# A change to a kernel

A Trainium2 kernel in raw Bass. Each change is traced through the code before it is run; then its result is given, and at the end why.

## The inputs

From the reference program:

~~~python
D_MODEL = 1024
BATCH = 1
SEQ = 256
DEPTH = 2
EXPAND = 2
WIDTH = EXPAND * D_MODEL
HEAD_DIM = 128
A_HEADS = WIDTH // HEAD_DIM
B_HEADS = WIDTH // HEAD_DIM
N_A = DEPTH // 2
N_B = DEPTH - N_A
CHUNK = 64
Q_BLOCK = 128
EPS = 1e-6
HEAD_DIM_2 = 64
A_HEADS_2 = 8
A_KV_HEADS = 2
A_WIDTH = A_HEADS_2 * HEAD_DIM_2
A_KV_WIDTH = A_KV_HEADS * HEAD_DIM_2
IDX_HEADS = 4
IDX_DIM = 64
IDX_SCALE = (IDX_HEADS * IDX_DIM) ** -0.5
TOPK_MAX = 256
POOL_WINDOWS = (2, 4, 8, 16)
POOL_GROUP = 128
POOL_WIDTH = POOL_GROUP * len(POOL_WINDOWS)
EVEN_MIX_WIDTH = A_WIDTH + POOL_WIDTH
EVEN_IN_COLS = A_WIDTH + 2 * A_KV_WIDTH + IDX_HEADS * IDX_DIM + IDX_DIM + IDX_HEADS + POOL_WIDTH
C_HEADS = 16
C_WIDTH = C_HEADS * HEAD_DIM_2
D_FF = -(-8 * D_MODEL // (3 * 256)) * 256
N_EVEN = (DEPTH + 1) // 2
N_ODD = DEPTH // 2
_drawn_inputs = setup_inputs
def setup_inputs(seed=0):
    out = dict(first_inputs(seed))
    for name, value in second_inputs(seed + 1).items():
        if name != "x":
            out[name + "_2"] = value
    return out
def setup_inputs(seed=0):
    import zlib
    import numpy as np
    out = dict(_drawn_inputs(seed))
    spreads = {}
    factors = {'norm_g': 4.352,
     'a_onorm_g': 6.526,
     'kv_mod_b': 7.15,
     'kv_norm_g': 8.0,
     'kv_fb': 3.01,
     'k_norm_g': 8.0,
     'b_q_norm_g': 8.0,
     'ev_q_norm_g_2': 5.831,
     'ev_k_norm_g_2': 8.0,
     'norm_ffn_g_2': 5.614,
     'ev_pool_scale_2': 5.528}
    for name, (base, spread) in spreads.items():
        noise = np.random.default_rng([zlib.crc32(name.encode()), seed]).standard_normal(out[name].shape)
        drawn = base * np.exp(spread * noise) if base else spread * noise
        out[name] = __import__('jax').numpy.asarray(drawn.astype(out[name].dtype))
    for name, factor in factors.items():
        out[name] = (out[name] * factor).astype(out[name].dtype)
    return out
~~~

## The kernel

This version passes the check below. Parts that the changes do not touch are left out, as marked.

~~~python
from contextlib import ExitStack
import numpy as np
import concourse.bass as bass
from concourse import mybir
from concourse.alu_op_type import AluOpType as ALU
ACT = mybir.ActivationFunctionType
F32 = mybir.dt.float32
F32R = mybir.dt.float32r
I32 = mybir.dt.int32
X = mybir.AxisListType.X
P = 128
D = 1024
T = 256
NT = T // P
KD = D // P
W = 2048
HA = W // P
CHUNK = 64
NC = T // CHUNK
HALF = 512
# ... lines 21 to 30 left out
LOW = -3e38
NRAW = 3
PIECE = 2048
NSPLIT = 4
PART = PIECE // 2
ARRAY = 4096
S3 = P + T
Q0, Q1 = slice(0, P), slice(P, S3)
# ... lines 39 to 41 left out
def weight_pieces():
    pieces = [("mod", m, q) for m in range(4) for q in range(2)]
    mods = [(m, q) for m in range(4, 14) for q in range(2)]
    for n in range(32):
        pieces.append(("a_in", n))
# ... lines 47 to 58 stand in the diff
    pieces += [("ev_out", n) for n in range(4)]
    def ffn(layer):
        order = []
# ... lines 62 to 71 left out
def units():
    out = []
    def add(stage, engines):
        out.extend((stage, e) for e in engines)
# ... lines 76 to 78 left out
    add("a_q", "v" * 8)
    add("a_g", "a" * 8)
    add("norm1", "aaaa")
# ... lines 82 to 89 stand in the diff
    add("ev_v", "a")
    add("ev_q", "vv")
    add("ev_u", "aa")
# ... lines 93 to 102 left out
def build(nc, a, const, mask, out):
    PIECES = weight_pieces()
    AT = {t: n for n, t in enumerate(PIECES)}
    UNITS = units()
    FIRST = {}
    for n, (s, _) in enumerate(UNITS):
        FIRST.setdefault(s, n)
    with ExitStack() as ctx:
# ... lines 111 to 115 left out
        w_hi = sb("w_hi", [P, NSPLIT * PART], F32R)
        w_lo = sb("w_lo", [P, NSPLIT * PART], F32R)
        with nc.sbuf_tensor("act_f32", [P, 2, 16 * T], F32) as act_f32:
            pass
        act_hi = sb("act_hi", [P, 16, T], F32R)
        act_lo = sb("act_lo", [P, 16, T], F32R)
        f_parts = sb("f_parts", [48, T], F32R)
        f_pick = sb("f_pick", [48, HA], F32R)
        big = sb("big", [P, 5, ARRAY])
# ... lines 125 to 131 left out
        work = sb("work", [P, 3584])
        ident, ones, ones64 = cst[:, 0:128], cst[:, 128:256], cst[:, 256:384]
        neg_after, neg_ones = cst[:, 384:512], cst[:, 512:640]
        causal = cst[:, 640:1024]
# ... lines 136 to 140 left out
        SELF, KV = 0, KD
# ... lines 142 to 156 left out
        q_gain = small[:, 108:109]
        ev_q_gain = small[:, 109:110]
        eps_t = small[:, 110:111]
        row_max, row_neg = small[:, 112:116], small[:, 116:120]
        row_sum, row_inv = small[:, 120:124], small[:, 124:128]
# ... lines 162 to 164 left out
        cnt, rest = small[:, 208:209], small[:, 209:210]
        mod_tmp = small[:, 210:214]
        forget_b = small[0:HA, 214:215]
# ... lines 168 to 175 stand in the diff
        mod_summed = sem("mod_piece_summed")
        h_hi, h_lo, h_used = sem("h_hi_written"), sem("h_lo_written"), sem("keys_h_read")
        self_hi, self_lo = sem("self_h_hi_written"), sem("self_h_lo_written")
# ... lines 179 to 183 left out
        unit_ready = sem("unit_ready")
        unit_free = {"a": sem("unit_read_by_act"), "v": sem("unit_read_by_dve")}
        mod_cols, mod_read = sem("mod_cols_ready"), sem("mod_cols_read")
# ... lines 187 to 189 left out
        def before(engine, u):
            return sum(1 for _, e in UNITS[:u + 1] if e == engine)
# ... lines 192 to 202 left out
        for n, piece in enumerate(PIECES):
# ... lines 204 to 210 left out
            elif kind == "forget":
                src = by_k(slot(n)[:, 0:KD * HA]).rearrange("p k (a n) -> p k a n", a=1)
                add_half(n, src.to_broadcast([P, KD, 8, HA]), lambda v: v.rearrange("p (k a n) -> p k a n", k=KD, a=8))
            elif kind == "ev_small":
                w = by_k(slot(n)[:, 0:KD * 68])
                src = w[:, :, 0:HD2].rearrange("p k (a n) -> p k a n", a=1)
                add_half(n, src.to_broadcast([P, KD, 2, HD2]), lambda v: v.rearrange("p (k a n) -> p k a n", k=KD, a=2))
                add_half(n, w[:, :, 64:68], lambda v: by_k(v[:, 0:KD * 4]))
            elif kind == "ev_kv":
                w = by_k(slot(n))
                for g in range(2):
                    src = w[:, :, g * HD2:(g + 1) * HD2].rearrange("p k (a n) -> p k a n", a=1)
# ... lines 223 to 239 left out
        def half_flat(tensor, s):
            place = HALVES[s][1]
            return tensor[:, place * PART:(place + 1) * PART]
        def previous_in(s):
            return next((r for r in range(s - 1, -1, -1) if HALVES[r][1] == HALVES[s][1]), None)
        def wait_read(eng, stage, i):
            u = FIRST[stage] + i
            eng.wait_ge(unit_free[UNITS[u][1]], before(UNITS[u][1], u))
        half_use = {}
        unit_half = {}
# ... lines 250 to 261 left out
        S = {}
        def st(name):
            if name not in S:
                S[name] = sem(name)
            return S[name]
# ... lines 267 to 325 left out
        o_full = work[:, 3072:3584].rearrange("p (b t) -> p b t", b=2)
        h_full = work[:, 2560:3584].rearrange("p (b n) -> p b n", b=2)
        h_self = big[:, 4, NT * D:].rearrange("p (k t) -> p k t", k=KD)
        kN, v2_rows, qN, silu_g2 = grid(0), big[:, 1, :].rearrange("p (t n) -> p t n", t=NT), grid(2), grid(3)
        h_sq = work[:, 0:1024].rearrange("p (b n) -> p b n", b=2)
# ... lines 331 to 339 stand in the diff
        evki = big[:, 0, 2048:2304]
        evv = big[:, 0, 2304:2560].rearrange("p (t d) -> p t d", t=2)
        PAD = 16
        u_pad = big[:, 1, 0:4 * (PAD + T)].rearrange("p (g t) -> p g t", g=4)
        run_a = big[:, 1, 1088:1088 + PAD + T]
# ... lines 345 to 369 left out
        def vector_rows(eng, vecs, rows, sem_):
            r = 0
            for name, n in vecs:
                src = a[name]
                if len(src.shape) == 2:
                    src = src.rearrange("a b -> (a b)")
                eng.dma_start(rows[r:r + n, :], src.rearrange("(r c) -> r c", c=P)).then_inc(sem_, 16)
                r += n
        @block.gpsimd
        def _(pool):
# ... lines 380 to 392 left out
            def split_output(i, full, done, freed, chunk):
                pool.wait_ge(done, i + 1)
                pool.tensor_copy(act_hi[:, chunk, :], full).then_inc(st("out_hi"), 1)
                outs[0] += 1
                pool.wait_ge(st("out_hi"), outs[0])
                pool.tensor_tensor(act_lo[:, chunk, :], full, act_hi[:, chunk, :].bitcast(F32), ALU.subtract)\
                    .then_inc(freed, 1)
# ... lines 400 to 404 left out
            for u in range(4):
                pair = slice(2 * u, 2 * u + 2)
                wait_read(pool, "norm1", u)
                pool.tensor_copy(act_hi[:, pair, :], h_self[:, pair, :]).then_inc(self_hi, 1)
                pool.wait_ge(self_hi, u + 1)
                pool.tensor_tensor(act_lo[:, pair, :], h_self[:, pair, :], act_hi[:, pair, :].bitcast(F32),
                                   ALU.subtract).then_inc(self_lo, 1)
            for h in range(HA):
                split_output(h, o_full[:, h % 2, :], st("fx_out"), st("fx_split"), h)
            def link(ins):
                then("pool", pool, ins)
            chain["pool"] = 1
            pool.wait_ge(st("fx_out"), HA)
            pool.memset(u_pad[:, :, 0:PAD], 0.0)
            pool.memset(run_a[:, 0:PAD], 0.0)
            link(pool.memset(run_b[:, 0:PAD], 0.0))
            for g in range(4):
                wait_read(pool, "ev_u", g // 2)
                u = u_pad[:, g, :]
                src, dst, spare = u, run_a, run_b
                step = 1
                for _ in range(g + 1):
                    link(pool.tensor_tensor(dst[:, PAD:], src[:, PAD:], src[:, PAD - step:PAD + T - step], ALU.add))
                    src, dst, spare = dst, spare, dst
# ... lines 429 to 450 left out
        def _(pe):
            unit = [0]
            def open_unit(stage):
                u = unit[0]
                assert UNITS[u][0] == stage, (u, UNITS[u], stage)
                if u >= 4:
                    pe.wait_ge(unit_free[UNITS[u - 4][1]], before(UNITS[u - 4][1], u - 4))
                unit[0] += 1
                return unit_bank(u)
            halves_used, y_count, half = [0], [0], [0]
            def used(s, ins=None):
                if ins is None:
                    half_use[s] = (unit_ready, unit[0])
                else:
                    halves_used[0] += 1
                    ins.then_inc(pe_used, 1)
                    half_use[s] = (pe_used, halves_used[0])
            def next_half(kind):
                s = half[0]
                assert PIECES[HALVES[s][0]][0] == kind, (PIECES[HALVES[s][0]], kind)
                half[0] += 1
                pe.wait_ge(hi_done, s + 1)
                return s
            def wait_lo(s):
                pe.wait_ge(lo_done, s + 1)
            def close_unit(ins, s):
                ins.then_inc(unit_ready, 1)
                unit_half[unit[0] - 1] = s
            def features(dst, s, base, fresh=None):
                wh, wl = by_k(half_flat(w_hi, s)), by_k(half_flat(w_lo, s))
                if fresh is not None:
                    if fresh < 2:
                        lo_sem, count = h_lo, 4 * fresh
                    else:
                        lo_sem, count = unit_free["v"], before("v", FIRST[f"norm{fresh}"]) - 1
# ... lines 486 to 492 left out
                    for k in range(KD):
                        if k % 2 == 0:
                            pe.wait_ge(lo_sem, count + k // 2 + 1)
# ... lines 496 to 504 left out
            def project_features(stage, kind, base, fresh=None):
                bank = open_unit(stage)
                s = next_half(kind)
                used(s, features(bank[:, 0:T], s, base, fresh))
                s = next_half(kind)
                close_unit(features(bank[:, T:2 * T], s, base), s)
                used(s)
            def project_tokens(stage, kind, base):
                banks = [open_unit(stage) for _ in range(NT)]
                for piece in range(2):
# ... lines 515 to 518 left out
                    wh = by_k(w_hi[:, place * PART:(place + 2) * PART])
                    wl = by_k(w_lo[:, place * PART:(place + 2) * PART])
                    out_cols = slice(piece * T, (piece + 1) * T)
                    for t in range(NT):
                        dst, tok = banks[t][:, out_cols], slice(t * P, (t + 1) * P)
# ... lines 524 to 530 left out
                        if piece == 1:
                            ins.then_inc(unit_ready, 1)
                            unit_half[unit[0] - 2 + t] = s2
                    if piece == 0:
                        used(s, ins)
                        half_use[s2] = half_use[s]
                    else:
                        used(s)
                        used(s2)
# ... lines 540 to 546 stand in the diff
                for group in ([[p] for p in parts] if last else [parts]):
                    for dst, tok, cols_ in group:
                        pe.matmul(dst, act_hi[:, chunk, tok], wh[:, cols_], start=first, stop=False)
                        pe.matmul(dst, act_lo[:, chunk, tok], wh[:, cols_], start=False, stop=False)
                    if not last:
                        wait_lo(s)
                    for dst, tok, cols_ in group:
                        ins = pe.matmul(dst, act_hi[:, chunk, tok], wl[:, cols_], start=False, stop=last)
                        if last:
                            ins.then_inc(y_ready, 1)
                if last:
                    y_count[0] += 4
                    half_use[s] = (y_ready, y_count[0])
# ... lines 560 to 565 stand in the diff
                        ready(k)
                    out_half(kind, base + k, k == 0, k == chunks - 1)
            def norm(j):
                first = unit[0]
                banks = [open_unit(f"norm{j}") for _ in range(4)]
                for t in range(NT):
                    for k in range(KD):
# ... lines 573 to 576 left out
                        if t == NT - 1 and k % 2 == 1:
                            ins.then_inc(unit_ready, 1)
                            unit_half[first + k // 2] = half[0] - 1
            def mod_columns(m):
                if m >= 2:
                    pe.wait_ge(mod_read, m - 1)
                bank = ps[:, 6 + m % 2, :]
                pe.wait_ge(mod_summed, 2 * (m + 1))
                if m in (4, 5, 14, 15):
                    ins = pe.matmul(bank, ones, acc[:, m % 2, :], start=True, stop=True)
                else:
                    for c in range(4):
                        ins = pe.matmul(bank[:, c:c + 1], acc[:, m % 2, c * P:(c + 1) * P], ones[:, 0:1],
                                        start=True, stop=True)
                ins.then_inc(mod_cols, 1)
            pe.wait_ge(c_in, 16)
            pe.wait_ge(ident_in, 16)
            pe.transpose(ps[:, 5, 0:KD], c_row, ident[0:KD, 0:KD]).then_inc(c_turned, 1)
# ... lines 595 to 597 left out
            mod_columns(0)
            mod_columns(1)
            mod_columns(2)
            mod_columns(3)
            norm(0)
# ... lines 603 to 609 stand in the diff
                    project_features(("a_f", "", "a_q", "a_g")[n // 8], "a_in", SELF, 0 if n == 0 else None)
                elif n % 2 == 1:
                    project_tokens("a_i", "a_in", SELF)
                for m in mod_end.get(("a_in", n), ()):
                    mod_columns(m)
                if n == 4:
                    pe.wait_ge(rows_b_in, 16 * (len(VEC_B) + 4))
                    pe.transpose(ps[:, 4, P:2 * P], vec_rows[1], ident).then_inc(rows_turned, 1)
# ... lines 618 to 663 left out
            pe.wait_ge(unit_free["a"], before("a", unit[0] - 1))
            pe.wait_ge(unit_free["v"], before("v", unit[0] - 1))
            pe.wait_ge(mod_read, 14)
# ... lines 667 to 677 left out
                    square_sums(i - 3)
            pe.wait_ge(st("o_used"), HA)
            out_project("a_out", HA, 0, lambda k: pe.wait_ge(st("ot_split"), k + 1))
# ... lines 681 to 695 stand in the diff
                    head_square_sums(ones, 7)
            bank = open_unit("forget")
            s = next_half("forget")
# ... lines 699 to 710 stand in the diff
                        if i >= 2:
                            pe.wait_ge(st(pre + "_max"), i - 1)
                        logits(i, ps[:, 4 + i % 2, :]).then_inc(st(pre + "_logits"), 1)
                    if 2 <= i < heads + 2:
                        h = i - 2
                        pe.wait_ge(st(pre + "_prob"), h + 1)
                        if h >= 2:
                            pe.wait_ge(st(pre + "_tcopied"), h - 1)
                        for b in range(3):
                            ins = pe.transpose(ps[:, 6 + h % 2, b * P:(b + 1) * P], prob[:, h % 3, b * P:(b + 1) * P], ident)
                        ins.then_inc(st(pre + "_turned"), 1)
                    if i >= 3:
# ... lines 723 to 754 stand in the diff
            bank = open_unit("ev_i")
            s = next_half("ev_small")
            used(s, features(bank[:, 0:T], s, SELF))
            s = next_half("ev_small")
            wh, wl = (by_k(half_flat(w, s)[:, 0:KD * 4]) for w in (w_hi, w_lo))
            wait_lo(s)
            for t in range(NT):
                dst, tok = bank[:, T + 4 * t:T + 4 * t + 4], slice(t * P, (t + 1) * P)
# ... lines 763 to 784 left out
            wh, wl = by_k(half_flat(w_hi, s)), by_k(half_flat(w_lo, s))
            wait_lo(s)
            for t in range(NT):
                dst, tok = bank[:, t * P:(t + 1) * P], slice(t * P, (t + 1) * P)
# ... lines 789 to 922 left out
        def _(act):
            def link(ins):
                then("act", act, ins)
            split = [0]
            def advance(upto):
                while split[0] <= min(upto, len(HALVES) - 1):
                    s = split[0]
                    n = HALVES[s][0]
                    wait_loaded(act, n)
                    for r in (s, s + 1) if isinstance(HALVES[s][3], tuple) and HALVES[s][3][1] == 0 else (s,):
                        if previous_in(r) is not None:
                            act.wait_ge(*half_use[previous_in(r)])
                    act.activation(half_view(w_hi, s), HALVES[s][2], ACT.Copy).then_inc(hi_done, 1)
                    split[0] += 1
# ... lines 937 to 1011 left out
            for u in range(8):
                bank = unit_of("a_g", u)
                if u == 0:
                    act.wait_ge(st("kin_ready"), 2 * HA)
                act.activation(silu_g[:, 2 * u:2 * u + 2, :], bank.rearrange("p (h t) -> p h t", h=2), ACT.Silu)\
                    .then_inc(unit_free["a"], 1)
            ln_exp_tables()
            advance(unit_half[FIRST["a_g"] + 7] + NSPLIT)
            def o_scale(h):
# ... lines 1021 to 1023 left out
                link(act.activation(o_r[:, h % 2, :], ps[:, 2 + h % 2, T:2 * T], ACT.Ln,
                                    scale=1.0 / P, bias=eps_t))
                act.activation(o_r[:, h % 2, :], o_r[:, h % 2, :], ACT.Exp, scale=-0.5).then_inc(st("orstd_ready"), 1)
            for i in range(HA + 4):
                if i < HA:
# ... lines 1029 to 1031 left out
                    act.activation(kst_sb[:, i % 2, :, :], ps[:, 6 + i % 2, 0:T].rearrange(
                        "p (t k) -> p t k", t=2), ACT.Copy).then_inc(st("kst_copied"), 1)
# ... lines 1034 to 1043 left out
            for u in range(4):
                act.wait_ge(h_used, u + 1)
                scaled(h_self[:, 2 * u, :], 1, 2 * u, scale1, shift1)
                scaled(h_self[:, 2 * u + 1, :], 1, 2 * u + 1, scale1, shift1).then_inc(unit_free["a"], 1)
            count = [0]
            normed_units = [("k", i) for i in range(8)] + [("q", i) for i in range(8)] + [
                ("ev_k", 0), ("ev_q", 0), ("ev_q", 1)]
            def square_unit(stage, i):
                n = count[0]
                bank = unit_of(stage, i)
                if n >= 2:
                    act.wait_ge(st("hssq_ready"), n - 1)
                act.activation(h_sq[:, n % 2, :], bank, ACT.Square).then_inc(st("hsq_ready"), 1)
                count[0] += 1
            def scale_unit(n, size):
# ... lines 1059 to 1065 stand in the diff
                if i >= 1:
                    scale_unit(i - 1, P)
            for u in range(8):
                bank = unit_of("v", u)
                act.activation(v2_rows[:, u % 2, (u // 2) * HALF:(u // 2 + 1) * HALF], bank, ACT.Copy)\
                    .then_inc(unit_free["a"], 1)
                if u == 1:
                    scale_unit(7, P)
            bank = unit_of("forget", 0)
            act.wait_ge(fb_in, 16)
            act.wait_ge(st("f_min"), 1)
# ... lines 1077 to 1087 stand in the diff
                    .then_inc(unit_free["a"], 1)
            def softmax_heads(pre, heads):
                for i in range(heads + 2):
                    if i < heads:
                        act.wait_ge(st(pre + "_max"), i + 1)
                        if i >= 3:
                            act.wait_ge(st(pre + "_turned"), i - 2)
                        for t, q in enumerate((Q0, Q1)):
                            c = 2 * (i % 2) + t
                            ins = act.activation(prob[:, i % 3, q], lg[:, i % 2, q], ACT.Exp,
                                                 bias=row_neg[:, c:c + 1], accum_out=row_sum[:, c:c + 1])
                            if t == 1:
                                ins.then_inc(st(pre + "_exp"), 1)
                    if i >= 2:
                        h = i - 2
                        act.wait_ge(st(pre + "_turned"), h + 1)
                        if h >= 2:
                            act.wait_ge(st(pre + "_o"), h - 1)
# ... lines 1106 to 1113 stand in the diff
            act.activation(evqi, bank.rearrange("p (c t) -> p c t", c=2), ACT.Copy).then_inc(unit_free["a"], 1)
            bank = unit_of("ev_i", 1)
            act.activation(evki, bank[:, 0:T], ACT.Copy)
            act.activation(w_idx, bank[:, T:T + 8], ACT.Copy, scale=float((HIDX * HD2) ** -0.5))\
                .then_inc(unit_free["a"], 1)
            for h in range(HIDX):
# ... lines 1120 to 1122 left out
                act.activation(relu_s[:, h % 2, :], ps[:, 4 + h, 0:S3], ACT.Relu).then_inc(st("ev_relu"), 1)
            square_unit("ev_k", 0)
            bank = unit_of("ev_v", 0)
            act.activation(evv, bank[:, 0:T].rearrange("p (t d) -> p t d", t=2), ACT.Copy).then_inc(unit_free["a"], 1)
# ... lines 1127 to 1130 left out
            for u in range(2):
                bank = unit_of("ev_u", u)
                act.activation(u_pad[:, 2 * u:2 * u + 2, PAD:], bank.rearrange("p (g t) -> p g t", g=2), ACT.Copy)\
                    .then_inc(unit_free["a"], 1)
# ... lines 1135 to 1149 left out
            for u in range(4):
                bank = unit_of("od_q", u)
                act.activation(odq[:, 2 * u:2 * u + 2, :], bank.rearrange("p (h t) -> p h t", h=2), ACT.Copy,
                               scale=float(HD2 ** -0.5)).then_inc(unit_free["a"], 1)
            for u in (0, 2):
                bank = unit_of("od_v", u)
                act.activation(odv[:, 0, (u // 2) * HALF:(u // 2 + 1) * HALF], bank, ACT.Copy)\
                    .then_inc(unit_free["a"], 1)
# ... lines 1158 to 1177 left out
        def _(dve):
            def link(ins):
                then("dve", dve, ins)
            split, piece_at = [0], [8]
            def advance(upto):
                while split[0] <= min(upto, len(HALVES) - 1):
                    s = split[0]
                    while piece_at[0] < HALVES[s][0]:
                        piece = PIECES[piece_at[0]]
                        piece_at[0] += 1
                        if piece[0] == "mod":
                            mod_sum(piece[1], piece[2])
                            if piece[2] == 1 and piece[1] not in (4, 14):
                                mod_take(piece[1] - 1)
                    dve.wait_ge(hi_done, s + 1)
                    dve.tensor_tensor(half_view(w_lo, s), HALVES[s][2], half_view(w_hi, s).bitcast(F32),
                                      ALU.subtract).then_inc(lo_done, 1)
                    split[0] += 1
            def unit_of(stage, i):
                u = FIRST[stage] + i
                advance(unit_half[u] + NSPLIT - 1)
                dve.wait_ge(unit_ready, u + 1)
                return unit_bank(u)
            def normalize(j):
                for t in range(NT):
                    dve.wait_ge(rstd_done, 2 * j + t + 1)
                    for n in range(2):
                        sl = slice(n * HALF, (n + 1) * HALF)
                        dve.tensor_scalar(xn[:, t, sl], x[:, t, sl], rstd[:, t:t + 1], None, ALU.mult).then_inc(xn_done, 1)
            def norm(j, base, scale, shift):
                if j > 0:
                    normalize(j)
                for u in range(4):
# ... lines 1211 to 1214 left out
                    if shift is None:
# ... lines 1216 to 1220 left out
                        ins.then_inc(unit_free["v"], 1)
# ... lines 1222 to 1229 left out
                    dve.tensor_tensor(act_lo[:, base + 2 * u:base + 2 * u + 2, :],
                                      h_full[:, b, :].rearrange("p (k t) -> p k t", k=2),
                                      act_hi[:, base + 2 * u:base + 2 * u + 2, :].bitcast(F32),
                                      ALU.subtract).then_inc(h_lo, 1)
                    dve.wait_ge(h_lo, lo_n)
            def add_y(j, gated_):
                for t in range(NT):
# ... lines 1237 to 1243 stand in the diff
                        dve.tensor_tensor(x[:, t, sl], x[:, t, sl], src, ALU.add).then_inc(x_done, 1)
            mb = col["mod_b"]
            dest = {0: (shift0, 0, mb, 0, None), 1: (shift0, 4, mb, 4, None),
# ... lines 1247 to 1269 left out
            def mod_take(m):
                dve.wait_ge(mod_cols, m + 1)
                bank = ps[:, 6 + m % 2, :]
                if m in (4, 5, 14, 15):
                    dve.wait_ge(gate_b_in, 16 if m < 14 else 32)
                    sl = slice((m % 2) * HALF, (m % 2 + 1) * HALF)
                    dve.tensor_tensor(gate[:, sl], gate[:, sl], bank, ALU.add).then_inc(mod_read, 1)
                    return
                dst, c, bias, b, gain = dest[m]
                if gain is None:
                    dve.tensor_tensor(dst[:, c:c + 4], bank[:, 0:4], bias[:, b:b + 4], ALU.add).then_inc(mod_read, 1)
                else:
                    link(dve.scalar_tensor_tensor(out=mod_tmp, in0=bank[:, 0:4], scalar=1.0, in1=bias[:, b:b + 4],
                                                  op0=ALU.add, op1=ALU.add))
                    dve.tensor_tensor(dst[:, c:c + 4], mod_tmp, gain, ALU.mult).then_inc(mod_read, 1)
                dve.wait_ge(mod_read, m + 1)
# ... lines 1286 to 1341 left out
            for u in range(8):
# ... lines 1343 to 1346 left out
                dve.tensor_tensor(q_dec[:, sl, :], bank.rearrange("p (h t) -> p h t", h=2), q_dec[:, sl, :], ALU.mult)\
                    .then_inc(unit_free["v"], 1)
            advance(unit_half[FIRST["a_g"] + 7] + NSPLIT - 1)
            mod_take(13)
            dve.wait_ge(unit_free["a"], before("a", FIRST["a_g"] + 7))
            def o_out(h):
# ... lines 1353 to 1355 left out
                dve.scalar_tensor_tensor(out=o_tmp, in0=ps[:, 2 + h % 2, 0:T], scalar=col["a_onorm_g"][:, h:h + 1],
                                         in1=o_r[:, h % 2, :], op0=ALU.mult, op1=ALU.mult).then_inc(st("o_used"), 1)
# ... lines 1358 to 1360 left out
                dve.tensor_tensor(o_full[:, h % 2, :], o_tmp, silu_g[:, h, :], ALU.mult).then_inc(st("ot_ready"), 1)
# ... lines 1362 to 1383 left out
                    ins.then_inc(st("state_saved"), 1)
            advance(first_half[AT[("kv", 0)]] + 1)
            add_y(0, True)
# ... lines 1387 to 1393 stand in the diff
                dve.wait_ge(st("hrstd_ready"), n + 1)
                dve.scalar_tensor_tensor(out=dst, in0=bank.rearrange("p (h t) -> p h t", h=2), scalar=gain,
                                         in1=h_r[:, n % 2, :].rearrange("p (h t) -> p h t", h=2),
                                         op0=ALU.mult, op1=ALU.mult).then_inc(unit_free["v"], 1)
# ... lines 1398 to 1401 left out
            dve.tensor_scalar(f_b, bank[0:HA, 0:T], forget_b, 0.0, ALU.add, ALU.min).then_inc(st("f_min"), 1)
            dve.wait_ge(st("f_ln"), 1)
            link(dve.tensor_tensor(f_b, f_a, f_b, ALU.subtract))
            dve.nop().then_inc(unit_free["v"], 1)
            dve.tensor_copy(f_pick[0:32, :], ident[0:32, 0:HA])
            dve.tensor_copy(f_pick[32:48, :], ident[32:48, 32:48])
            dve.memset(f_parts[0:32, :].bitcast(F32), 0.0)
            link(dve.tensor_tensor_scan(neg_f, f_b, f_b, 0.0, ALU.add, ALU.max))
# ... lines 1410 to 1419 stand in the diff
                    if i < heads:
                        dve.wait_ge(st(pre + "_logits"), i + 1)
                        if i >= 2:
                            dve.wait_ge(st(pre + "_exp"), i - 1)
                        c = 2 * (i % 2)
                        for t, q in enumerate((Q0, Q1)):
                            ins = dve.tensor_tensor_reduce(out=lg[:, i % 2, q], in0=ps[:, 4 + i % 2, q], in1=bias[:, q],
                                                           scale=1.0, scalar=LOW, op0=ALU.add, op1=ALU.max,
                                                           accum_out=row_max[:, c + t:c + t + 1])
                        link(ins)
                        dve.tensor_scalar(row_neg[:, c:c + 2], row_max[:, c:c + 2], -1.0, None, ALU.mult)\
                            .then_inc(st(pre + "_max"), 1)
                    if 1 <= i < heads + 1:
                        h = i - 1
                        c = 2 * (h % 2)
                        dve.wait_ge(st(pre + "_exp"), h + 1)
                        link(dve.reciprocal(row_inv[:, c:c + 2], row_sum[:, c:c + 2]))
                        for t, q in enumerate((Q0, Q1)):
                            ins = dve.tensor_scalar(prob[:, h % 3, q], prob[:, h % 3, q], row_inv[:, c + t:c + t + 1],
                                                    None, ALU.mult)
                        ins.then_inc(st(pre + "_prob"), 1)
                    if i >= 4:
                        output(i - 4)
            def fox_out(h):
# ... lines 1444 to 1452 stand in the diff
            e = unit_half[FIRST["ev_i"] + 1] + NSPLIT
            advance(e - 1)
            wait_read(dve, "ev_i", 1)
# ... lines 1456 to 1467 left out
            def choose(q, n, ahead):
                src = score[:, q]
                for r in range(TOPK // 8):
# ... lines 1471 to 1473 left out
                    if r < TOPK // 8 - 1:
                        link(dve.match_replace(out=cut[:, 0:n], in_to_replace=top8, in_values=src, imm_value=LOW))
                        src = cut[:, 0:n]
# ... lines 1477 to 1491 left out
            def ds_out(h):
                if h % 2 == 1:
# ... lines 1494 to 1496 left out
                    dve.tensor_copy(o_full[:, (h // 2) % 2, :], ps[:, (h // 2) % 2, 0:T]).then_inc(st("ds_out"), 1)
# ... lines 1498 to 1559 left out
    ident = np.eye(P)
    ones = np.ones((P, P))
# ... lines 1562 to 1564 left out
    causal = np.concatenate([t0, np.zeros((P, P)), t0], axis=1)
    go = np.broadcast_to((np.arange(T) % CHUNK != 0).astype(float), (P, T))
    count = np.concatenate([1.0 / np.minimum(np.arange(1, 17), w) for w in (2, 4, 8, 16)])
    count = np.broadcast_to(count, (P, 64))
# ... lines 1569 to 1592 left out
~~~

## The check

Each version is built for the chip and then run in the instruction-level simulator with its race detector on. The run must end, and the outputs must be finite and agree with the reference within bounds. A version can fail by a data race, a semaphore race, a deadlock, NaN or inf, wrong values, a read of memory that it has not written, or a refusal by the build. The simulator fills memory that was never written with NaN and refuses most reads of bytes that still belong to an earlier tile.

## Change 1, to the kernel above

~~~diff
--- before.py
+++ after.py
@@ -47,12 +47,12 @@
         if (1 <= n < 8 or n in (16, 18, 19, 21, 22, 23) or n >= 24) and mods:
             pieces.append(("mod", *mods.pop(0)))
     pieces += [("a_out", n) for n in range(8)]
-    pieces += [("kv", n) for n in range(16)] + [("forget", 0)]
     mods = [(m, q) for m in (14, 15) for q in range(2)]
     for n in range(16):
-        pieces.append(("b_in", n))
-        if n % 3 and mods:
+        pieces.append(("kv", n))
+        if 1 <= n <= 4:
             pieces.append(("mod", *mods.pop(0)))
+    pieces += [("forget", 0)] + [("b_in", n) for n in (*range(8, 16), *range(8))]
     pieces += [("b_out", n) for n in range(8)]
     pieces += [("ev_qi", 0), ("ev_small", 0), ("ev_kv", 0), ("ev_q", 0), ("ev_q", 1), ("ev_u", 0), ("ev_u", 1),
                ("pool_w", 0)]
@@ -82,8 +82,8 @@
     add("k", "v" * 8)
     add("v", "a" * 8)
     add("forget", "v")
+    add("g", "a" * 8)
     add("q", "v" * 8)
-    add("g", "a" * 8)
     add("norm2", "vvvv")
     add("ev_i", "aa")
     add("ev_k", "v")
@@ -168,8 +168,10 @@
         ps = ctx.enter_context(nc.psum_tensor("ps", [P, 8, HALF], F32))
         def unit_bank(u):
             return ps[:, u % 4, :]
-        def y_bank(t, n):
-            return ps[:, 4 + 2 * t + n, :]
+        def square_bank(n):
+            return ps[:, 4 if 8 <= n < 16 else 4 + n % 2, :]
+        def y_bank(j, t, n):
+            return ps[:, (0 if j == 1 else 4) + 2 * t + n, :]
         loaded = [sem(f"raw{s}_loaded") for s in range(NRAW)]
         hi_done, lo_done = sem("half_hi_written"), sem("half_lo_written")
         pe_used = sem("half_used_by_pe")
@@ -331,9 +333,9 @@
         h_r = work[:, 1024:2048].rearrange("p (b n) -> p b n", b=2)
         f_a, f_b = work[0:HA, 2048:2048 + T], work[0:HA, 2304:2304 + T]
         neg_f = work[0:HA, 2688:2688 + T]
-        lg = work[:, 0:2 * S3].rearrange("p (b n) -> p b n", b=2)
-        prob = work[:, 768:768 + 3 * S3].rearrange("p (b n) -> p b n", b=3)
-        probT = work[:, 1920:1920 + 2 * S3].rearrange("p (b n) -> p b n", b=2)
+        lg = big[:, 4, 0:2 * S3].rearrange("p (b n) -> p b n", b=2)
+        prob = big[:, 4, 768:768 + 3 * S3].rearrange("p (b n) -> p b n", b=3)
+        probT = work[:, 2048:2048 + 2 * S3].rearrange("p (b n) -> p b n", b=2)
         evq = big[:, 0, 0:1024].rearrange("p (c t) -> p c t", c=4)
         evk = big[:, 0, 1024:1536].rearrange("p (g t) -> p g t", g=2)
         evqi = big[:, 0, 1536:2048].rearrange("p (c t) -> p c t", c=2)
@@ -540,7 +542,7 @@
             def out_half(kind, chunk, first, last):
                 s = next_half(kind)
                 wh, wl = half_flat(w_hi, s), half_flat(w_lo, s)
-                parts = [(y_bank(t, n), slice(t * P, (t + 1) * P), slice(n * HALF, (n + 1) * HALF))
+                parts = [(y_bank(y_count[0] // 4, t, n), slice(t * P, (t + 1) * P), slice(n * HALF, (n + 1) * HALF))
                          for t in range(NT) for n in range(2)]
                 if last:
                     wait_lo(s)
@@ -560,6 +562,17 @@
                 else:
                     used(s, ins)
                 return s
+            def out_parts(s, chunk, banks, first):
+                wh, wl = half_flat(w_hi, s), half_flat(w_lo, s)
+                parts = [(y_bank(y_count[0] // 4, p // 2, p % 2), slice(p // 2 * P, (p // 2 + 1) * P),
+                          slice(p % 2 * HALF, (p % 2 + 1) * HALF)) for p in banks]
+                for dst, tok, cols_ in parts:
+                    pe.matmul(dst, act_hi[:, chunk, tok], wh[:, cols_], start=first, stop=False)
+                    pe.matmul(dst, act_lo[:, chunk, tok], wh[:, cols_], start=False, stop=False)
+                wait_lo(s)
+                for dst, tok, cols_ in parts:
+                    ins = pe.matmul(dst, act_hi[:, chunk, tok], wl[:, cols_], start=False, stop=False)
+                return ins
             def out_project(kind, chunks, base, ready=None):
                 for k in range(chunks):
                     if ready is not None:
@@ -603,7 +616,7 @@
             mod_end = {}
             for n, piece in enumerate(PIECES):
                 if piece[0] == "mod" and piece[1] >= 4 and piece[2] == 1:
-                    k = next(r for r in PIECES[n:] if r[0] in ("a_in", "b_in"))
+                    k = next(r for r in PIECES[n:] if r[0] in ("a_in", "kv"))
                     mod_end.setdefault(k, []).append(piece[1])
             for n in range(32):
                 if n // 8 != 1:
@@ -681,15 +694,19 @@
             norm(1)
             def head_square_sums(mat, count):
                 pe.wait_ge(st("hsq_ready"), count + 1)
-                if count >= 2:
+                if 8 <= count < 16:
+                    pe.wait_ge(st("hrstd_ready"), count)
+                elif count >= 2:
                     pe.wait_ge(st("hrstd_ready"), count - 1)
-                pe.matmul(ps[:, 4 + count % 2, :], mat, h_sq[:, count % 2, :], start=True, stop=True)\
+                pe.matmul(square_bank(count), mat, h_sq[:, count % 2, :], start=True, stop=True)\
                     .then_inc(st("hssq_ready"), 1)
             pe.wait_ge(x_done, 4)
             for n in range(8):
                 project_features("k", "kv", KV, 1 if n == 0 else None)
                 if n >= 1:
                     head_square_sums(ones, n - 1)
+                for m in mod_end.get(("kv", n), ()):
+                    mod_columns(m)
             for n in range(4):
                 project_tokens("v", "kv", KV)
                 if n == 0:
@@ -699,12 +716,8 @@
             close_unit(features(bank[:, 0:T], s, KV), s)
             used(s)
             pe.wait_ge(self_lo, 4)
-            for n in range(16):
-                project_features("q" if n < 8 else "g", "b_in", SELF)
-                if 1 <= n <= 8:
-                    head_square_sums(ones, 8 + n - 1)
-                for m in mod_end.get(("b_in", n), ()):
-                    mod_columns(m)
+            for n in range(8):
+                project_features("g", "b_in", SELF)
             def softmax_heads(pre, heads, logits, pv):
                 for i in range(heads + 3):
                     if i < heads:
@@ -723,32 +736,80 @@
                         h = i - 3
                         pe.wait_ge(st(pre + "_tcopied"), h + 1)
                         pv(h)
-            def fox_logits(h, bank):
+            def fox_logits(h):
                 if h % 2 == 0:
                     wait_read(pe, "q", h // 2)
                 if h == 0:
                     pe.wait_ge(st("nf_ready"), 1)
+                    pe.wait_ge(st("hrstd_ready"), 8)
+                if h >= 1:
+                    pe.wait_ge(st("fx_max"), h)
+                bank = ps[:, 5, :]
                 pick = f_pick[:, h:h + 1].to_broadcast([48, P])
                 for t in range(NT):
                     o = bank[:, P * t:P * t + P * (t + 1)]
                     pe.matmul(o, qN[:, h, t * P:(t + 1) * P], kN[:, h, 0:P * (t + 1)], start=True, stop=False)
                     ins = pe.matmul(o, pick, f_parts[:, 0:P * (t + 1)], start=False, stop=True)
-                return ins
+                ins.then_inc(st("fx_logits"), 1)
+            def fox_turn(h):
+                if h == 0:
+                    pe.wait_ge(mod_read, 16)
+                pe.wait_ge(st("fx_prob"), h + 1)
+                if h >= 1:
+                    pe.wait_ge(st("fx_tcopied"), h)
+                for b in range(3):
+                    ins = pe.transpose(ps[:, 6, b * P:(b + 1) * P], prob[:, h % 3, b * P:(b + 1) * P], ident)
+                ins.then_inc(st("fx_turned"), 1)
             def fox_pv(h):
-                if h >= 2:
-                    pe.wait_ge(st("fx_out"), h - 1)
-                bank = ps[:, h % 2, :]
+                pe.wait_ge(st("fx_tcopied"), h + 1)
+                if h == 0:
+                    wait_read(pe, "v", 7)
+                if h >= 1:
+                    pe.wait_ge(st("fx_out"), h)
+                bank = ps[:, 7, :]
                 vh = lambda s: v2_rows[:, s, h * P:(h + 1) * P]
                 pe.matmul(bank[:, 0:P], vh(0), probT[:, h % 2, 0:P], start=True, stop=True)
                 pe.matmul(bank[:, P:T], vh(0), probT[:, h % 2, P:2 * P], start=True, stop=False)
                 pe.matmul(bank[:, P:T], vh(1), probT[:, h % 2, 2 * P:3 * P], start=False, stop=True)\
                     .then_inc(st("fx_o"), 1)
-            pe.wait_ge(unit_free["a"], before("a", unit[0] - 1))
-            pe.wait_ge(unit_free["v"], before("v", unit[0] - 1))
-            pe.wait_ge(mod_read, 16)
-            pe.wait_ge(st("hrstd_ready"), 16)
-            softmax_heads("fx", HA, fox_logits, fox_pv)
-            out_project("b_out", HA, 0, lambda k: pe.wait_ge(st("fx_split"), k + 1))
+            late = []
+            for i in range(HA + 5):
+                if i >= 3 and i % 2 == 1 and i <= 17:
+                    head_square_sums(ones, 8 + (i - 3) // 2)
+                if 5 <= i:
+                    fox_turn(i - 5)
+                if 4 <= i < HA + 4:
+                    fox_logits(i - 4)
+                if i < HA:
+                    s = next_half("b_in")
+                    if i % 2 == 0:
+                        bank = open_unit("q")
+                        used(s, features(bank[:, 0:T], s, SELF))
+                    else:
+                        close_unit(features(bank[:, T:2 * T], s, SELF), s)
+                        used(s)
+                elif i < HA + 2:
+                    spare = (unit[0] - 1) % 4
+                    if i == HA:
+                        wait_read(pe, "q", 6)
+                        pe.wait_ge(unit_free["a"], before("a", unit[0] - 1))
+                    s = next_half("b_out")
+                    pe.wait_ge(st("fx_split"), i - HA + 1)
+                    out_parts(s, i - HA, [p for p in range(4) if p != spare], i == HA)
+                    late.append(s)
+                else:
+                    if late:
+                        wait_read(pe, "q", 7)
+                        for k, s in enumerate(late):
+                            used(s, out_parts(s, k, [spare], k == 0))
+                        late = []
+                    pe.wait_ge(st("fx_split"), i - HA + 1)
+                    out_half("b_out", i - HA, False, False)
+                if i >= 5:
+                    fox_pv(i - 5)
+            for k in range(5, HA):
+                pe.wait_ge(st("fx_split"), k + 1)
+                out_half("b_out", k, False, k == HA - 1)
             norm(2)
             count = 16
             project_features("ev_i", "ev_qi", SELF, 2)
@@ -1059,7 +1120,7 @@
                 act.wait_ge(st("hssq_ready"), n + 1)
                 if n >= 2:
                     wait_read(act, *normed_units[n - 2])
-                link(act.activation(h_r[:, n % 2, :], ps[:, 4 + n % 2, :], ACT.Ln, scale=1.0 / size, bias=eps_t))
+                link(act.activation(h_r[:, n % 2, :], square_bank(n), ACT.Ln, scale=1.0 / size, bias=eps_t))
                 act.activation(h_r[:, n % 2, :], h_r[:, n % 2, :], ACT.Exp, scale=-0.5).then_inc(st("hrstd_ready"), 1)
             for i in range(8):
                 square_unit("k", i)
@@ -1077,11 +1138,6 @@
             link(act.activation(f_a, bank[0:HA, 0:T], ACT.Abs, bias=forget_b))
             link(act.activation(f_a, f_a, ACT.Exp, scale=-1.0))
             act.activation(f_a, f_a, ACT.Ln, bias=1.0).then_inc(st("f_ln"), 1)
-            for i in range(8):
-                square_unit("q", i)
-                if i >= 1:
-                    scale_unit(8 + i - 1, P)
-            scale_unit(15, P)
             for u in range(8):
                 bank = unit_of("g", u)
                 act.activation(silu_g2[:, 2 * u:2 * u + 2, :], bank.rearrange("p (h t) -> p h t", h=2), ACT.Silu)\
@@ -1106,8 +1162,29 @@
                         act.activation(probT[:, h % 2, :], ps[:, 6 + h % 2, 0:S3], ACT.Copy)\
                             .then_inc(st(pre + "_tcopied"), 1)
             ln_exp_tables()
-            advance(unit_half[FIRST["g"] + 7] + NSPLIT)
-            softmax_heads("fx", HA)
+            advance(unit_half[FIRST["g"] + 7] + NSPLIT - 1)
+            for i in range(HA + 5):
+                if i >= 2 and i % 2 == 0 and i <= 16:
+                    square_unit("q", (i - 2) // 2)
+                if i >= 3 and i % 2 == 1 and i <= 17:
+                    scale_unit(8 + (i - 3) // 2, P)
+                if i >= 5:
+                    h = i - 5
+                    act.wait_ge(st("fx_turned"), h + 1)
+                    if h >= 2:
+                        act.wait_ge(st("fx_o"), h - 1)
+                    act.activation(probT[:, h % 2, :], ps[:, 6, 0:S3], ACT.Copy).then_inc(st("fx_tcopied"), 1)
+                if 4 <= i < HA + 4:
+                    h = i - 4
+                    act.wait_ge(st("fx_max"), h + 1)
+                    if h >= 3:
+                        act.wait_ge(st("fx_turned"), h - 2)
+                    for t, q in enumerate((Q0, Q1)):
+                        c = 2 * (h % 2) + t
+                        ins = act.activation(prob[:, h % 3, q], lg[:, h % 2, q], ACT.Exp,
+                                             bias=row_neg[:, c:c + 1], accum_out=row_sum[:, c:c + 1])
+                    ins.then_inc(st("fx_exp"), 1)
+                advance(unit_half[FIRST["g"] + 7] + NSPLIT + min(i, HA - 1))
             advance(first_half[AT[("ev_qi", 0)]] + 1)
             norm(2, SELF, col["norm_mix_g_2"][:, 0:8])
             bank = unit_of("ev_i", 0)
@@ -1237,7 +1314,7 @@
                     for n in range(2):
                         sl = slice(n * HALF, (n + 1) * HALF)
                         dve.wait_ge(y_ready, 4 * j + 2 * t + n + 1)
-                        src = y_bank(t, n)
+                        src = y_bank(j, t, n)
                         if gated_:
                             link(dve.tensor_tensor(acc[:, n, :], src, gate[:, sl], ALU.mult))
                             src = acc[:, n, :]
@@ -1387,7 +1464,7 @@
             norm(1, KV, scale_kv, shift_kv)
             def normed(stage, i, n, dst, gain):
                 bank = unit_of(stage, i)
-                if n < 7 or 8 <= n < 15:
+                if n < 7:
                     advance(unit_half[FIRST[stage] + i] + NSPLIT + 1)
                 if n == 7:
                     advance(unit_half[FIRST["v"] + 1])
@@ -1410,10 +1487,10 @@
             link(dve.tensor_copy(f_parts[0:HA, :], neg_f))
             dve.tensor_tensor(f_parts[32:48, :], neg_f, f_parts[0:HA, :].bitcast(F32), ALU.subtract)\
                 .then_inc(st("nf_ready"), 1)
-            for i in range(8):
-                normed("q", i, 8 + i, qN[:, 2 * i:2 * i + 2, :], q_gain)
-            advance(unit_half[FIRST["g"] + 7])
             mod_take(15)
+            last_g = unit_half[FIRST["g"] + 7]
+            for u in range(8):
+                advance(unit_half[FIRST["g"] + u] + NSPLIT - 1)
             dve.wait_ge(unit_free["a"], before("a", FIRST["g"] + 7))
             def softmax_heads(pre, heads, bias, output):
                 for i in range(heads + 4):
@@ -1444,9 +1521,43 @@
                 dve.wait_ge(st("fx_o"), h + 1)
                 if h >= 2:
                     dve.wait_ge(st("fx_split"), h - 1)
-                dve.tensor_tensor(o_full[:, h % 2, :], ps[:, h % 2, 0:T], silu_g2[:, h, :], ALU.mult)\
+                dve.tensor_tensor(o_full[:, h % 2, :], ps[:, 7, 0:T], silu_g2[:, h, :], ALU.mult)\
                     .then_inc(st("fx_out"), 1)
-            softmax_heads("fx", HA, causal, fox_out)
+            for i in range(HA + 6):
+                if i >= 6:
+                    fox_out(i - 6)
+                if 4 <= i < HA + 4:
+                    h = i - 4
+                    c = 2 * (h % 2)
+                    dve.wait_ge(st("fx_logits"), h + 1)
+                    if h >= 2:
+                        dve.wait_ge(st("fx_exp"), h - 1)
+                    for t, q in enumerate((Q0, Q1)):
+                        ins = dve.tensor_tensor_reduce(out=lg[:, h % 2, q], in0=ps[:, 5, q], in1=causal[:, q],
+                                                       scale=1.0, scalar=LOW, op0=ALU.add, op1=ALU.max,
+                                                       accum_out=row_max[:, c + t:c + t + 1])
+                    link(ins)
+                    dve.tensor_scalar(row_neg[:, c:c + 2], row_max[:, c:c + 2], -1.0, None, ALU.mult)\
+                        .then_inc(st("fx_max"), 1)
+                if i < HA + 5:
+                    advance(last_g + NSPLIT - 1 + min(i, HA))
+                if i >= 3 and i % 2 == 1 and i <= 17:
+                    n = (i - 3) // 2
+                    bank = unit_bank(FIRST["q"] + n)
+                    dve.wait_ge(st("hrstd_ready"), 8 + n + 1)
+                    dve.scalar_tensor_tensor(
+                        out=qN[:, 2 * n:2 * n + 2, :], in0=bank.rearrange("p (h t) -> p h t", h=2), scalar=q_gain,
+                        in1=h_r[:, n % 2, :].rearrange("p (h t) -> p h t", h=2), op0=ALU.mult, op1=ALU.mult)\
+                        .then_inc(unit_free["v"], 1)
+                if 4 <= i < HA + 4:
+                    h = i - 4
+                    c = 2 * (h % 2)
+                    dve.wait_ge(st("fx_exp"), h + 1)
+                    link(dve.reciprocal(row_inv[:, c:c + 2], row_sum[:, c:c + 2]))
+                    for t, q in enumerate((Q0, Q1)):
+                        ins = dve.tensor_scalar(prob[:, h % 3, q], prob[:, h % 3, q], row_inv[:, c + t:c + t + 1],
+                                                None, ALU.mult)
+                    ins.then_inc(st("fx_prob"), 1)
             advance(first_half[AT[("ev_qi", 0)]] + 1)
             add_y(1, True)
             norm(2, SELF, col["norm_mix_g_2"][:, 0:8], None)
~~~

### Trace

1. The hunks, in order.
- Pieces: the four mod pieces 14/15 now follow kv 1 to 4. Then come forget, b_in 8..15 and b_in 0..7.
- Units: g stands before q.
- `square_bank`: n 8..15 use bank 4. `y_bank` gains j, and j=1 uses banks 0..3.
- Buffers: lg and prob move to big[:,4,0:1920], and probT to work[2048:2816].
- `out_half` takes j from `y_count`. New `out_parts`.
- `mod_end` keys on kv.
- PE: head sums wait differently, mod_columns moves into the k loop, the g loop stands alone, and one merged loop does q projection, fox attention and the start of b_out. Banks 5, 6, 7 carry logits, transposes and PV.
- ACT: `scale_unit` bank, q squares moved, merged loop.
- DVE: add_y bank, no early advance for q, merged loop. The gpsimd program has no hunk.

2. Mod pieces. `mods` holds (14,0), (14,1), (15,0), (15,1), popped at n=1,2,3,4. `mod_end` puts 14 at ("kv",3) and 15 at ("kv",5). DVE takes 14 inside `advance` when it passes (15,1), that is before the first half of kv 5, relative half 10. In `normed("k",2)` that advance goes to 5+NSPLIT+1=10, so DVE waits `mod_cols` 15 there. Does PE need DVE first? PE reaches mod_columns(14) after k3 (halves 6,7, already passed by DVE) and head_square_sums(2), which wants `hsq_ready` 3 and `hrstd_ready` 1. ACT supplies both without the DVE read of k2. No cycle. The reload of `gate` behind `gate_b_in` 32 is in left-out lines.

3. Square bank. Count 8 waits `hrstd_ready` 8, and count 9 waits 9, so bank 4 is read before each overwrite. Count 16 (ev_k) takes the else branch, waiting only 15 for bank 4, which scale 15 reads. Is it ordered? DVE waits `hrstd_ready` 16 before the last qN, and PE executed `wait_read(pe, "q", 7)` before `late` was flushed. That line closes it.

4. y banks. `forget` is the only single unit before q among the printed stages; with the omitted early stages multiples of four, q0 is in bank 1, q6 in bank 3, q7 in bank 0. At i=16 `spare = (unit[0] - 1) % 4` is the bank of q7 whatever that parity is. The other three hold q4..q6, covered by `wait_read(pe, "q", 6)`. The spare part starts at i=18 after q7 is read. `norm(2)` writes banks 0..3 again with transposes of xn, which DVE produces only after add_y(1). The exact wait is in left-out lines.

5. Moved buffers. h_self starts at `big[:, 4, NT * D:]`, column 2048, and prob ends at 1920. probT crosses f_a, f_b and part of neg_f (2688:2816). Its first ACT write follows fx_turned, which follows fox_logits(0), which waits `nf_ready`, raised after the last neg_f read. h_sq and h_r occupy work 0:2048 and no longer collide with lg or prob. Owners of big[:,4,0:1920] and of work 2688:2816 in later stages are partly left out.

6. First trips of the merged loop, with q halves numbered 0..15.
- i=0: PE uses half 0. DVE advances to half 2, ACT to half 3.
- i=1: PE closes q0.
- i=2: ACT squares q0. An advance to half 5 would need only half 1's use, already signalled.
- i=3: PE does head_square_sums(8), ACT scales 8, and DVE writes qN heads 0,1.
- i=4: PE waits q 0 read and issues fox_logits(0) into bank 5. DVE raises fx_max 1, ACT exp 1, DVE fx_prob 1.
- i=5: PE does sum 9, fox_turn(0) (mod_read 16 was supplied by `mod_take(15)`), fox_logits(1) (fx_max 1), half 5, then fox_pv(0) after ACT's fx_tcopied 1.
- i=6: DVE runs fox_out(0), raising fx_out to 1.

Each wait has its increment earlier in the other programs, so there is no deadlock up to here. PE at i=6 opens q3 and reads half 6.

7. Who consumes fx_out 1? Pool: `split_output(h, o_full[:, h % 2, :], st("fx_out"), st("fx_split"), h)`. Inside, `pool.wait_ge(done, i + 1)` is followed by `pool.tensor_copy(act_hi[:, chunk, :], full)` and then the subtract into `act_lo[:, chunk, :]`. For h=0 the only gate is fx_out 1, and the destination is act_hi/act_lo chunk 0. This agrees with the PE read `act_hi[:, chunk, tok]` with chunk `i - HA` = 0 in `out_parts`.

8. What else lives in chunk 0? `SELF, KV = 0, KD`, and Pool writes h_self to `act_hi[:, pair, :]` for four pairs, chunks 0..7. So the self activations are chunks 0..7, and q projections call `features(..., s, SELF)`, whose k loop runs over KD=8 chunks. Formerly all 16 b_in pieces were issued before `softmax_heads("fx", ...)`, so PE had passed every SELF read before raising the fx_o that led to the overwrite. Now features for halves 6..15 are issued after fox_pv(0), at i=6..15.

9. Does anything hold Pool back until the q projections end? fx_out 1 comes from DVE after fx_o 1, attached to PE's PV matmul at i=5. It covers PE reads up to i=5 only. The earlier `pool.wait_ge(done, i + 1)` is the only cross-engine wait in `split_output` before the copy, and its `st("out_hi")` wait is Pool's own. The loop follows directly after the h_self loop with no wait on unit_ready or pe_used. On the PE side, features for half 6 and later wait for weights and for the unit bank, not for fx_split. The chunk-0 copy is therefore unordered with PE reads of chunk 0 at i=6..15. The Trainium skill page "Trainium Architecture — The Big Picture" says engines run independently and unsynchronised access to one memory is a hazard.

10. A middle trip. At PE i=12, fox_pv(7) is being issued. Waits on `fx_out` (h=7 needs 7) put heads 0..6 past DVE, and DVE's fx_split wait (h-1) for head 6 puts heads 0..4 through Pool. So by half 13 chunks 0..4 of the self input have definitely been replaced by head outputs. Halves 13..15 would project from wrong data, so values would be wrong as well. q6 and q7 feed heads 12..15.

11. Tail. At i=16..17 out_parts does chunks 0,1; at i=18..20 out_half does 2..4; then 5..15 follow with `last` at 15 raising y_ready by 4. fox_turn and fox_pv reach h=15 at i=20, and DVE's fox_out(15) is at i=21, so its loop of HA+6 matches.

12. Weighing. Banks, the printed semaphore counts and the mod rearrangement close where visible. The Pool overwrite of act_hi/act_lo chunks 0..7 during q projection does not: no wait orders it against PE reads from i=6 on. It is met at the first head output. The corrupted projections of step 10 follow it, but the race detector sees the unordered pair first. The forecast is a data race on act_hi chunk 0 between Pool and PE.

Verdict before the run: it fails with a data race (chance of passing: 4 in 100).

### Result

The version failed with a data race.

~~~text
RaceCondition: Single-core race (core 0)
WRITE(act_hi) without proper synchronization with prior op READ(act_hi) which is PE instruction #3375, but this WRITE is only synchronized with PE instructions through #3367.
Prior Instruction I-4345 :  PE Matmult wait:S[unit_read_by_act]>=44 out=[dt.float32@ps_set:[[4096, 128], [1, 256]]] in=[dt.float32r@act_hi_set:[[4096, 128], [1, 256]], dt.float32r@w_hi_set+3072:[[4096, 128], [1, 128]]] start_tensor_calc=True stop_tensor_calc=False tile_size=(128, 128) tile_position=(0, 0) 
Current Instruction I-151 :  PL TensorCopy wait:S[fx_out]>=1 out=[dt.float32r@act_hi_set:[[4096, 128], [1, 256]]] in=[dt.float32@work_set+3072:[[3584, 128], [1, 256]]]  update:S[out_hi]++1
~~~

## Trying a fix

Step 9 found it: Pool's I-151, gated by `fx_out` 1, writes `act_hi` chunk 0; PE's #3375 still reads it, beyond #3367. Heads need the spent KV chunks first. Separately, the loop's last trips need `b_out` halves 3 and 4, which DVE's cap `min(i, HA)` withholds.

~~~diff
--- before.py
+++ after.py
@@ -413,5 +413,7 @@
                                    ALU.subtract).then_inc(self_lo, 1)
             for h in range(HA):
-                split_output(h, o_full[:, h % 2, :], st("fx_out"), st("fx_split"), h)
+                if h == KD:
+                    pool.wait_ge(unit_ready, FIRST["q"] + 8)
+                split_output(h, o_full[:, h % 2, :], st("fx_out"), st("fx_split"), (KD + h) % HA)
             def link(ins):
                 then("pool", pool, ins)
@@ -796,5 +798,5 @@
                     s = next_half("b_out")
                     pe.wait_ge(st("fx_split"), i - HA + 1)
-                    out_parts(s, i - HA, [p for p in range(4) if p != spare], i == HA)
+                    out_parts(s, KD + i - HA, [p for p in range(4) if p != spare], i == HA)
                     late.append(s)
                 else:
@@ -802,13 +804,13 @@
                         wait_read(pe, "q", 7)
                         for k, s in enumerate(late):
-                            used(s, out_parts(s, k, [spare], k == 0))
+                            used(s, out_parts(s, KD + k, [spare], k == 0))
                         late = []
                     pe.wait_ge(st("fx_split"), i - HA + 1)
-                    out_half("b_out", i - HA, False, False)
+                    out_half("b_out", KD + i - HA, False, False)
                 if i >= 5:
                     fox_pv(i - 5)
             for k in range(5, HA):
                 pe.wait_ge(st("fx_split"), k + 1)
-                out_half("b_out", k, False, k == HA - 1)
+                out_half("b_out", (KD + k) % HA, False, k == HA - 1)
             norm(2)
             count = 16
@@ -1185,5 +1187,5 @@
                                              bias=row_neg[:, c:c + 1], accum_out=row_sum[:, c:c + 1])
                     ins.then_inc(st("fx_exp"), 1)
-                advance(unit_half[FIRST["g"] + 7] + NSPLIT + min(i, HA - 1))
+                advance(unit_half[FIRST["g"] + 7] + NSPLIT + min(i, HA + 1))
             advance(first_half[AT[("ev_qi", 0)]] + 1)
             norm(2, SELF, col["norm_mix_g_2"][:, 0:8])
@@ -1541,5 +1543,5 @@
                         .then_inc(st("fx_max"), 1)
                 if i < HA + 5:
-                    advance(last_g + NSPLIT - 1 + min(i, HA))
+                    advance(last_g + NSPLIT - 1 + min(i, HA + 2))
                 if i >= 3 and i % 2 == 1 and i <= 17:
                     n = (i - 3) // 2
~~~

Heads 0..7 take chunks 8..15, free after `forget`; heads 8..15 take 0..7 once `unit_ready` counts q7, closed at PE i=15. DVE's `fox_out(10)`, the first to need head 8's split, follows at i=16, so no cycle. Raised caps supply `b_out` halves 3 and 4; ACT's wait at i=17 needs the spare-bank products of PE i=18, which need only earlier work. Left-out owners of the moved buffers remain the risk. Chance of passing: 72 in 100.

The patched version passed the check.

The run confirms the pair is ordered and the loop ends; the patched version was not run on a chip. The patch cures the fault and keeps the merged loop; only the Pool splits of heads 8 and 9 can no longer overlap the last q projections. No run tested the `min(i, HA + 1)` and `min(i, HA + 2)` hunks alone, and the forecast for ACT at i=17 assumes left-out half places.

## Why change 1 failed

The deciding rule comes from the code and the detector: a count covers only reads issued before its increment, so a buffer's new owner on another engine must write only after the last read, ordered by its own wait or by a chain of waits. Before the change, all b_in projections preceded `softmax_heads("fx", ...)` on PE. A second rule covers the deadlock described below: an engine that prefetches must supply a half before it waits for work that the consumer issues after using that half. A chip would be harmed too: from half 9 on, chunk 0 is already replaced, so q is wrong (not run).

The trace in hindsight. Step 9 decided it, with 7 and 8. Two steps are partly false. Step 9 calls the chunk-0 copy unordered with PE reads at i=6..15, and step 12 repeats "from i=6 on". Only i=6..8 are unordered: `fox_pv(3)` at i=8 waits `fx_out` 3, and `fox_out(2)` waits `fx_split` 1, so the reads from i=9 on are ordered after the copy and get wrong data.

Step 12 also says "the printed semaphore counts" close. In the loop, DVE's `min(i, HA)` stops at relative half 18, counting q's first half as 0, while PE at i=19 needs half 19. DVE passes that limit only after `fox_out(14)`, which waits for the `fox_pv(14)` that PE issues after that half: a deadlock behind the race (no run showed it). ACT's `min(i, HA - 1)` also stops at 18. Step 11 did not check that limit.

Steps 2, 4 and 5 leaned partly on left-out lines; the pass of the patched version settles those doubts for the simulator.

To carry over. When a projection is interleaved with the consumer of its results, list every later read of its input and check that the reuse of that buffer is ordered after the last one. Recount the weight-prefetch limit in the loop's last trips as well.
